# A change to a kernel

A Trainium2 kernel in Tile. Each change is traced through the code before it is run; then its result is given, and at the end why.

## The inputs

From the reference program:

~~~python
D_MODEL = 1024
BATCH = 1
SEQ = 256
DEPTH = 2
GRID_W = 64
CTX_LEN = 256
EPS = 1e-6
MIX_WIDTH = 1024
GMLP_CHUNK = 128
GMLP_GROUPS = 4
GMLP_GROUP_DIM = 128
GMLP_WIDTH = GMLP_GROUPS * GMLP_GROUP_DIM
HGRN_HEADS = 4
HGRN_EXPAND = 128
HGRN_HEAD_V = 128
HGRN_WIDTH = HGRN_HEADS * HGRN_HEAD_V
EVEN_IN = 2 * GMLP_WIDTH + 5 * HGRN_WIDTH
GDN_HEADS = 4
GDN_HEAD_DIM = 128
GDN_WIDTH = GDN_HEADS * GDN_HEAD_DIM
GDN_CONV = 5
MLA_HEADS = 8
MLA_NOPE = 64
MLA_ROPE = 32
MLA_V = 64
MLA_Q_RANK = 256
MLA_KV_RANK = 128
MLA_WIDTH = MLA_HEADS * MLA_V
MLA_SCALE = (MLA_NOPE + MLA_ROPE) ** -0.5
ODD_IN = 4 * GDN_WIDTH + 4 * GDN_HEADS + MLA_Q_RANK + MLA_KV_RANK + MLA_ROPE
ROPE_THETA = 10000.0
ATTN_BLOCK = 128
SCAN_CHUNK = 64
N_GROUPS = 4
EXPERTS_PER_GROUP = 8
N_EXPERTS = N_GROUPS * EXPERTS_PER_GROUP
TOP_K = 2
EXPERT_FF = 512
MOE_BLOCK = 256
kernel_name = 'hybrid_gmlp_hgrn2_gdn_mla_hmoe_trunk'
~~~

The reference program's inputs, by name, type and shape:

~~~text
x: float32 [1, 256, 1024]
c: float32 [1, 1024]
ctx: float32 [1, 256, 1024]
c_ctx: float32 [1024]
ada_w: float32 [2, 1024, 6144]
ada_b: float32 [2, 6144]
norm_mix_w: float32 [2, 1024]
norm_ffn_w: float32 [2, 1024]
even_w_in: float32 [1, 1024, 3584]
even_w_out: float32 [1, 1024, 1024]
gmlp_norm_w: float32 [1, 512]
gmlp_ws: float32 [1, 4, 128, 128]
gmlp_bs: float32 [1, 4, 128]
hgrn_lb_logits: float32 [2, 3, 512]
hgrn_norm_w: float32 [1, 512]
odd_w_in: float32 [1, 1024, 2480]
odd_w_out: float32 [1, 1024, 1024]
gdn_conv_w: float32 [1, 5, 1536]
gdn_a_log: float32 [1, 2, 4]
gdn_dt_bias: float32 [1, 2, 4]
gdn_norm_w: float32 [1, 128]
mla_q_norm_w: float32 [1, 256]
mla_wq_up: float32 [1, 256, 768]
mla_kv_norm_w: float32 [1, 128]
mla_wkv_up: float32 [1, 128, 1024]
mla_qk_norm_q: float32 [1, 96]
mla_qk_norm_k: float32 [1, 96]
router_group_w: float32 [2, 1024, 4]
router_group_b: float32 [2, 4]
router_expert_w: float32 [2, 1024, 32]
router_expert_b: float32 [2, 32]
moe_w_gate: float32 [2, 32, 1024, 512]
moe_w_up: float32 [2, 32, 1024, 512]
moe_w_down: float32 [2, 32, 512, 1024]
~~~

## The kernel

This version passes the check below. Parts that the changes do not touch are left out, as marked.

~~~python
from contextlib import ExitStack
import numpy as np
import concourse.bass as bass
import concourse.tile as tile
from concourse import mybir
from concourse.bass import ds
import concourse._compat as _compat
def _warn_once_fixed(msg, *args, **kwargs):
    kwargs.pop("level", None)
    pass
_compat.warn_once_per_call_stack = _warn_once_fixed
_compat.log.warn_once_per_call_stack = _warn_once_fixed
# ... lines 13 to 15 left out
except Exception:
    pass
# ... lines 18 to 21 left out
I32 = mybir.dt.int32
U8 = mybir.dt.uint8
AF = mybir.ActivationFunctionType
OP = mybir.AluOpType
AX = mybir.AxisListType
PSUM = bass.MemoryType.PSUM
D = 1024
NE = 32
FF = 512
CAP = 64
GRP = 4
# ... lines 33 to 38 stand in the diff
    return ap.bitcast(F32)
def interleave(gens, others):
    gens, others = list(gens), list(others)
    while gens:
        gens = [g for g in gens if next(g, 0) is None]
        others = [g for g in others if next(g, 0) is None]
class Trunk:
    def __init__(self, tc, ins, out, nw=12):
        self.tc = tc
        self.nc = tc.nc
        self.ins = ins
# ... lines 50 to 56 left out
    def consts(self, pool):
# ... lines 58 to 61 left out
        self.ident = pool.tile([128, 128], F32, name="c_ident")
        nc.vector.tensor_scalar(self.ident, it, 0.0, None, op0=OP.is_equal)
# ... lines 64 to 68 left out
        self.slotrow = pool.tile([128, GRP, CAP], F32, name="c_srow")
        nc.gpsimd.iota(self.slotrow, pattern=[[0, GRP], [1, CAP]], base=1, channel_multiplier=0,
                       allow_small_or_imprecise_dtypes=True)
        self.slotp = pool.tile([128, 1], F32, name="c_slotp")
# ... lines 73 to 87 left out
    def wload(self, src, shape):
        w = self.wpool.tile([128, 2048], F32, name="w")
        v = w
        if len(shape) == 3:
            v = w[:, 0:shape[1] * shape[2]].rearrange("p (a b) -> p a b", a=shape[1])
        self.nc.sync.dma_start(v, src)
        return v
    def split(self, src):
        nc = self.nc
        hi = self.whpool.tile([128, 1024], F32R, name="wh", bufs=2)
        n = src.shape[1] * src.shape[2]
        lo = self.whpool.tile([128, 1024], F32R, name="wl", bufs=2)
        hv, lv = [x[:, 0:n].rearrange("p (a b) -> p a b", a=src.shape[1]) for x in (hi, lo)]
        nc.scalar.activation(hv, src, AF.Copy)
        self.lo_eng[0].tensor_tensor(lv, src, f32(hv), op=OP.subtract)
        self.lo_eng = self.lo_eng[1:] + self.lo_eng[:1]
        return hv, lv
    def mm3(self, ps, a, b, start, stop):
        mm = self.nc.tensor.matmul
        mm(ps, a[0], b[0], start=start, stop=False)
        mm(ps, a[0], b[1], start=False, stop=False)
        mm(ps, a[1], b[0], start=False, stop=stop)
    def eload(self, src, shape):
        n = len(self.epools)
        p, name = self.epools[self.ecount % n]
        self.ecount += 1
# ... lines 114 to 139 stand in the diff
        nc = self.nc
        g4, e32 = lg[:, t, 0:4], lg[:, t, 4:36].rearrange("p (g e) -> p g e", g=4)
        mg = pool.tile([128, 1], F32, name="r_mg", bufs=2)
        nc.vector.tensor_reduce(mg, g4, axis=AX.X, op=OP.max)
        a = e32[:, :, :, None].to_broadcast([128, 4, 8, 8])
        b = e32[:, :, None, :].to_broadcast([128, 4, 8, 8])
        gt = pool.tile([128, 4, 8, 8], F32, name="r_gt", bufs=2)
        eq = pool.tile([128, 4, 8, 8], F32, name="r_eq", bufs=2)
        nc.vector.tensor_tensor(eq, b, a, op=OP.is_equal)
        sg = pool.tile([128, 4], F32, name="r_sg", bufs=2)
        nc.vector.scalar_tensor_tensor(sg, g4, mg, self.desc[:, 4:8], op0=OP.is_equal, op1=OP.mult)
        nc.vector.tensor_tensor(gt, b, a, op=OP.is_gt)
        rg = pool.tile([128, 1], F32, name="r_rg", bufs=2)
        nc.vector.tensor_reduce(rg, sg, axis=AX.X, op=OP.max)
        nc.vector.tensor_tensor(eq, eq, self.tie[:, None].to_broadcast([128, 4, 8, 8]), op=OP.mult)
        nc.vector.tensor_scalar(ohg[:, t], sg, rg, None, op0=OP.is_equal)
        nc.vector.tensor_add(gt, gt, eq)
        nc.vector.tensor_reduce(rank[:, t], gt, axis=AX.X, op=OP.add)
        nc.vector.scalar_tensor_tensor(selb[:, t].rearrange("p (g e) -> p g e", g=4), rank[:, t], 1.5,
                                       ohg[:, t, :, None].to_broadcast([128, 4, 8]), op0=OP.is_lt, op1=OP.mult)
        for i, tt in enumerate(before):
            nc.tensor.matmul(pr[:, 32 * t:32 * t + 32], self.ones_bf, selb[:, tt], start=(i == 0), stop=False)
        nc.tensor.matmul(pr[:, 32 * t:32 * t + 32], self.tri_bf, selb[:, t], start=not before, stop=True)
    def route_end(self, NT, lg, ohg, rank, selb, pr, keep, pool, psum):
        nc = self.nc
        pos, whl, counts, posT = keep
# ... lines 166 to 168 left out
        nc.vector.scalar_tensor_tensor(pos, pr[:, 0:NT * 32].rearrange("p (t e) -> p t e", t=NT), 1.0, selb, op0=OP.add,
                                       op1=OP.mult)
        nc.vector.tensor_copy(counts, cnt)
        ptp = psum.tile([128, 512], F32, name="mx", bufs=2)
# ... lines 173 to 175 left out
    def route_weights(self, NT, lg, ohg, rank, whl, pool):
# ... lines 177 to 179 left out
        tmp = pool.tile([128, 512], F32, name="tm", bufs=2)
        parts = [tmp[:, 32 * NT * k:32 * NT * (k + 1)].rearrange("p (t g e) -> p t g e", t=NT, g=4) for k in range(4)]
        oh, m = [], []
        for k in range(2):
            o = parts[k]
            for t in range(NT):
                nc.vector.scalar_tensor_tensor(o[:, t], rank[:, t], float(k), ohg[:, t, :, None].to_broadcast([128, 4, 8]),
                                               op0=OP.is_equal, op1=OP.mult)
            v = parts[2 + k]
            nc.vector.tensor_tensor(v, o, e32, op=OP.mult)
            x = pool.tile([128, NT], F32, name=f"r_m{k}")
            nc.vector.tensor_reduce(x, v.rearrange("p t g e -> p t (g e)"), axis=AX.X, op=OP.add)
            oh.append(o)
            m.append(x)
# ... lines 194 to 197 left out
        nc.vector.tensor_tensor(eg, g4, mg[:, :, None].to_broadcast([128, NT, 4]), op=OP.subtract)
# ... lines 199 to 203 left out
        nc.vector.tensor_reduce(pg, eg, axis=AX.X, op=OP.add)
        nc.vector.scalar_tensor_tensor(pg, d, 1.0, pg, op0=OP.add, op1=OP.mult)
        nc.vector.reciprocal(pg, pg)
        w2 = pool.tile([128, NT], F32, name="r_w2")
        nc.vector.tensor_mul(w2, pg, d)
        wt, wt2 = parts[2:]
        nc.vector.tensor_tensor(wt, oh[0], pg[:, :, None, None].to_broadcast(sh), op=OP.mult)
        nc.vector.tensor_tensor(wt2, oh[1], w2[:, :, None, None].to_broadcast(sh), op=OP.mult)
        nc.vector.tensor_add(wt, wt, wt2)
# ... lines 213 to 347 stand in the diff
        nc.vector.tensor_reduce(v, f32(S).rearrange("p (s t) -> p s t", s=2), axis=AX.X, op=OP.add)
        m = self.mp.tile([128, 8, GRP * CAP], F32, name="xT", bufs=2)
        m = m.rearrange("p c n -> p (c n)")[:, :D]
        nc.scalar.activation(m, mx5[0], AF.Copy, scale=v[:, 0:1])
# ... lines 352 to 399 stand in the diff
        self.overflow(l, NT, h2h, h2l, pos, whl, ov, first, x_sb, mx5)
    def overflow_list(self, NT, counts, pool):
        nc = self.nc
        KB = NT * 128 // CAP
        thr = pool.tile([128, KB], F32, name="ov_thr")
        nc.gpsimd.iota(thr, pattern=[[CAP, KB]], base=CAP, channel_multiplier=0, allow_small_or_imprecise_dtypes=True)
        cmp = pool.tile([128, 512], F32, name="tm", bufs=2)[:, :32 * KB].rearrange("p (e k) -> p e k", k=KB)
        nc.vector.tensor_tensor(cmp, counts[:, :, None].to_broadcast([128, 32, KB]),
                                thr[:, None, :].to_broadcast([128, 32, KB]), op=OP.is_gt)
        ext = pool.tile([128, 32], F32, name="ov_ext")
        nc.vector.tensor_reduce(ext, cmp, axis=AX.X, op=OP.add)
        tot = pool.tile([128, 1], F32, name="ov_tot")
        nc.vector.tensor_reduce(tot, ext, axis=AX.X, op=OP.add)
        nxi = pool.tile([128, 1], I32, name="ov_nxi")
        nc.vector.tensor_copy(nxi, tot)
        return ext, nxi
    def running_sum(self, ext, pool):
        nc = self.nc
        cum = ext
        for s in (1, 2, 4, 8, 16):
            c2 = pool.tile([128, 32], F32, name="ov_cum2", bufs=2)
            nc.vector.tensor_copy(c2[:, 0:s], cum[:, 0:s])
            nc.vector.tensor_add(c2[:, s:], cum[:, s:], cum[:, :32 - s])
            cum = c2
        return cum
    def overflow_block(self, i, NT, ext, cum, pos, whl, pool, out):
        nc = self.nc
        oh = pool.tile([128, 32], F32, name="ov_oh", bufs=2)
        be = pool.tile([128, 2], F32, name="ov_be", bufs=2)
        jk = pool.tile([128, NT, 32], F32, name="ov_jk", bufs=2)
        ei, px, wx = out
        nc.vector.tensor_scalar(oh, cum, float(i), None, op0=OP.is_le)
        nc.vector.tensor_reduce(be[:, 0:1], oh, axis=AX.X, op=OP.add)
        nc.vector.tensor_mul(oh, oh, ext)
        nc.vector.tensor_reduce(be[:, 1:2], oh, axis=AX.X, op=OP.add)
        nc.vector.tensor_scalar(be[:, 1:2], be[:, 1:2], -float(CAP), float(CAP * (i + 1)), op0=OP.mult, op1=OP.add)
        nc.vector.tensor_scalar(ei, be[:, 0:1], 31.0, None, op0=OP.min)
        nc.vector.tensor_scalar(oh, self.erow, be[:, 0:1], None, op0=OP.is_equal)
        ohb = oh[:, None, :].to_broadcast([128, NT, 32])
        nc.vector.tensor_tensor(jk, pos, ohb, op=OP.mult)
        nc.vector.tensor_reduce(px, jk, axis=AX.X, op=OP.add)
        nc.vector.tensor_scalar(px, px, be[:, 1:2], None, op0=OP.subtract)
# ... lines 442 to 464 stand in the diff
        MAXB = 2 * NT * 128 // CAP
        n_blk = nc.values_load(nxi[0:1, 0:1], min_val=0, max_val=MAXB)
        with tc.If(n_blk > first):
            cum = self.running_sum(ext, mp)
            ei = mp.tile([128, MAXB], I32, name="ov_ei")
            px = mp.tile([128, NT, MAXB], F32, name="ov_px")
            wx = mp.tile([128, NT, 2, MAXB], F32, name="ov_wx")
            for i in range(first, MAXB):
                self.overflow_block(i, NT, ext, cum, pos, whl, mp, (ei[:, i:i + 1], px[:, :, i], wx[:, :, :, i]))
            with tc.For_i(first, n_blk, 1) as i:
                e = nc.sync.value_load(ei[0:1, ds(i, 1)], min_val=0, max_val=31)
                W, = self.load_experts(l, [e])
                pc = mp.tile([128, NT], F32, name="ov_pc")
# ... lines 478 to 484 stand in the diff
        nc.gpsimd.tensor_tensor(out, out, self.mhalf[:, 0:1].to_broadcast(list(out.shape)), op=OP.pow)
    def early(self, pool, psum):
        nc = self.nc
        w8 = self.w8
        pw = psum.tile([128, 32], F32, name="ada", bufs=1)
        nc.tensor.transpose(pw, w8, self.ident[0:32, 0:32])
        self.mixw = pool.tile([128, 2, 8], F32, name="k_mixw")
        nc.vector.tensor_copy(self.mixw.rearrange("p l c -> p (l c)"), pw[:, 0:16])
        self.mixb = pool.tile([128, 2, 8], F32, name="k_mixb")
        nc.vector.tensor_copy(self.mixb[:, 0], pw[:, 16:24])
        nc.vector.tensor_scalar_add(self.mixb[:, 1], pw[:, 24:32], 1.0)
        self.m0 = pool.tile([128, 2, 2, 8], F32, name="k_m0")
        self.tri = []
        for n, op in (("U", OP.is_ge), ("L", OP.is_le), ("Us", OP.is_gt), ("Ls", OP.is_lt)):
            t = pool.tile([128, 128], F32R, name="o_" + n)
            nc.vector.tensor_scalar(t, self.iota, 0.0, None, op0=op)
            self.tri.append(t)
# ... lines 502 to 510 left out
        nc.vector.tensor_scalar(self.bm[:, 1], self.bm[:, 1], bp, None, op0=OP.is_equal)
    def ada_dma(self, l, n, c):
        r = slice(2048 * n, 2048 * n + 2048)
# ... lines 514 to 523 left out
        ps = psum.tile([128, 128], F32, name="ada", bufs=1)
# ... lines 525 to 532 left out
        pt = psum.tile([128, 2, 2, 32], F32, name="ada", bufs=1)
# ... lines 534 to 545 left out
        ps = self.ada_ps
# ... lines 547 to 556 left out
    def cond_consts(self, pool):
        nc = self.nc
        cc = pool.tile([128, 2, 8], F32, name="k_cc")
# ... lines 560 to 571 left out
    def colvecs(self, ada, m_shift, m_scale, norm_w, pool, name, ns):
        nc = self.nc
        B = pool.tile([128, ns, 8], F32, name=name + "B")
        A = pool.tile([128, ns, 8], F32, name=name + "A")
# ... lines 576 to 586 left out
    def ffn_mods(self, l, NS, ada, dram, pool, psum):
        nc = self.nc
        A, B = self.ffc[l] = self.colvecs(ada, 3, 4, self.ins["norm_ffn_w"][l], pool, f"f{l}", NS)
# ... lines 590 to 594 left out
        R = 16 * NS
        ps = psum.tile([128, 512], F32, name="ada", bufs=1)
# ... lines 597 to 610 left out
    def norm_T(self, xt, hT, pool, ptile, mods, ahead, inplace=False):
        nc = self.nc
        NS = len(xt) // 2
# ... lines 614 to 629 left out
        def chunk(c2):
            A, B = mods(c2)
# ... lines 632 to 649 left out
    def mix_mods(self, l, r, pool, psum):
        nc = self.nc
        pt = psum.tile([128, 4, 4, 32], F32, name="ada", bufs=1)
        for c in range(4):
            nc.tensor.transpose(pt[:, c].rearrange("p j s -> p (j s)"), r[:, c * 128:(c + 1) * 128], self.ident)
        pt = pt.rearrange("p c j s -> p j c s")
        w = self.mixw[:, l]
        A = pool.tile([128, 2, 8], F32, name=f"mA{l}")
        B = pool.tile([128, 2, 8], F32, name=f"mB{l}")
# ... lines 659 to 666 left out
        self.M, self.Ml, self.C, self.Cl = [], [], [], []
# ... lines 668 to 707 left out
    def win_dma(self, wv, c0, n=512):
        return [self.wload(wv[:, 4 * h:4 * h + 4, c0:c0 + n], [128, 4, n]) for h in range(2)]
    def proj_blocks(self, hT, W, tiles, acc, n=512, fill=None, before=None):
        ps = {}
# ... lines 712 to 725 left out
    def proj_T(self, hT, W, acc, T, fill=None):
        ps = {}
# ... lines 728 to 750 left out
        ps = psum.tile([128, 512], F32, name="mx", bufs=2)
# ... lines 752 to 758 left out
    def cat_transpose(self, src, dst, psum, bufs=2, name="mx"):
        nc = self.nc
        pt = psum.tile([128, 4, 128], F32, name=name, bufs=bufs)
# ... lines 762 to 766 left out
        pt = psum.tile([128, 4, 128], F32, name=name, bufs=bufs)
# ... lines 768 to 775 left out
    def hgrn(self, qT, kk, lfh, lfl, V, sgw, recT, ylast, pool, epool, psum):
# ... lines 777 to 815 left out
                ps = psum.tile([128, 4, 128], F32, name="mx", bufs=2)
# ... lines 817 to 864 left out
        def outp(t, y=None):
            O = psum.tile([128, 4, 128], F32, name="o", bufs=1)
# ... lines 867 to 873 left out
            last = y is not None
# ... lines 875 to 896 left out
        def head(t, first=False):
# ... lines 898 to 916 left out
    def even_mixer(self, ada, cat, S, fill, mods):
        nc, tc, ins = self.nc, self.tc, self.ins
        NT = 4
        mixT = self.mixT
        with tc.tile_pool(reuse_waits="tile", name="ev", bufs=1) as keep:
# ... lines 922 to 927 left out
            with tc.tile_pool(reuse_waits="tile", name="evh", bufs=1) as hTp, \
                    tc.tile_pool(reuse_waits="tile", name="evps", bufs=1, space=PSUM) as psum, ExitStack() as pst:
# ... lines 930 to 934 left out
                with self.xst:
                    xp, xt = self.xin
                    chunk = self.norm_T(xt, hT, xp, lambda i: psum.tile([128, 2, 256], F32, name="mx", bufs=2), mods, 2, True)
                    pz = self.proj_blocks(hT, S["z0"], range(NT), acc, before=chunk)
                    ws = xp.tile([128, 4, 128], F32, name="ws_in")
                    nc.sync.dma_start(ws, ins["gmlp_ws"][0].rearrange("g p q -> p g q"))
                    pw = psum.tile([128, 4, 128], F32, name="mx", bufs=2)
# ... lines 942 to 946 left out
                    pb = psum.tile([128, 4, 128], F32, name="mx", bufs=2)
# ... lines 948 to 987 left out
            with tc.tile_pool(reuse_waits="tile", name="hg", bufs=1) as pool, tc.tile_pool(reuse_waits="tile", name="hgps", bufs=1, space=PSUM) as psum:
                with tc.tile_pool(reuse_waits="tile", name="hgc", bufs=1) as hc:
# ... lines 990 to 994 left out
    def even_stream(self, key, hh):
# ... lines 996 to 1000 left out
        c0 = {"z0": 0, "z1": 512, "f0": 2048, "f1": 2560, "q": 1024, "i": 1536, "g": 3072}[key]
# ... lines 1002 to 1005 left out
    def out_proj(self, NT, catT, W, mx2, x_sb, pool, psum, done, late):
        nc = self.nc
        for s in reversed(range(NT // 2)):
# ... lines 1009 to 1029 left out
            for i in range(2):
                t = 2 * s + i
                for h in range(2):
                    tm = pool.tile([128, 512], F32, name="otm", bufs=2)
                    nc.vector.tensor_mul(tm, ps[i, h], mx2[s][:, 512 * h:512 * h + 512])
                    xv = x_sb[:, t, 512 * h:512 * h + 512]
                    (nc.gpsimd if h else nc.vector).tensor_add(xv, xv, tm)
            done((2 * s, 2 * s + 1))
    def router_mods(self, l, NS, AB, pool, psum):
        nc = self.nc
        A, B = AB
# ... lines 1041 to 1055 left out
    def ffn_logits(self, t, x, rwA, cst, lg, pool, psum):
        nc = self.nc
        xT = pool.tile([128, 8, 128], F32, name="xTt", bufs=2)
        xc = x.rearrange("p (k c) -> p c k", c=8)
        for c4 in range(2):
            ps = psum.tile([128, 4, 128], F32, name="mx", bufs=2)
# ... lines 1062 to 1117 left out
    def odd_mixer(self, ada, x_sb, x_done, S):
        nc, tc, ins = self.nc, self.tc, self.ins
        NT = 4
        held = ExitStack()
        keep = held.enter_context(tc.tile_pool(reuse_waits="tile", name="od", bufs=1, side="right"))
# ... lines 1123 to 1140 left out
        hp = xst.enter_context(tc.tile_pool(reuse_waits="tile", name="odh", bufs=1, side="right"))
        psum = xst.enter_context(tc.tile_pool(reuse_waits="tile", name="odps", bufs=1, space=PSUM))
        hT = [hp.tile([128, 8, 512], F32R, name=f"hT{i}") for i in range(2)]
        with tc.tile_pool(reuse_waits="tile", name="odx", bufs=1) as xp:
# ... lines 1145 to 1154 left out
        pc = psum.tile([128, 12, 8], F32, name="mx", bufs=2)
# ... lines 1156 to 1197 left out
                pt = psum.tile([128, 4, 128], F32, name="mx", bufs=2)
# ... lines 1199 to 1209 left out
        def conv(kind, w0, pa):
            ns = 1 if kind == "q" else 2
            T = 256 * ns
# ... lines 1213 to 1247 left out
                    kk = psum.tile([128, 4, 128], F32, name="mx", bufs=2)
# ... lines 1249 to 1258 left out
                pt = psum.tile([128, 4, 128], F32, name="mx", bufs=2)
# ... lines 1260 to 1264 left out
                pt = psum.tile([128, 4, 128], F32, name="mx", bufs=2)
# ... lines 1266 to 1294 left out
        with tc.tile_pool(reuse_waits="tile", name="gd2", bufs=1, side="right") as p2, tc.tile_pool(reuse_waits="tile", name="mla", bufs=1) as mp, \
                tc.tile_pool(reuse_waits="tile", name="gdps", bufs=1, space=PSUM) as psum:
# ... lines 1297 to 1303 left out
            def inverses(ts):
                for c in range(4):
                    B = Ball[:, :, ts[0]:ts[0] + 2].rearrange("p d t h i -> p d (t h) i")[:, :, :, 32 * c:32 * c + 32]
                    nc.scalar.activation(B, B, AF.Copy, scale=bv[:, c:c + 1])
                return [self.gdn_inverse(d, t, Ball, XD, Xf, p2, psum) for t in ts for d in range(2)]
            with tc.tile_pool(reuse_waits="tile", name="mla1", bufs=1) as p1:
# ... lines 1310 to 1318 left out
            with tc.tile_pool(reuse_waits="tile", name="mla2", bufs=1) as p1:
# ... lines 1320 to 1331 left out
    def decay(self, lhs, msk, lacol, pool, psum, g, ps, rl):
        nc = self.nc
        r = []
        for i, x in enumerate(lacol):
            r.append(pool.tile([128, 512], x.dtype, name=rl[i], bufs=ps[1]))
# ... lines 1337 to 1339 left out
        ps = psum.tile([128, 512], F32, name=ps[0], bufs=2)
# ... lines 1341 to 1346 left out
    def gdn_decays(self, la, Ball, tri, keep, pool, psum):
        nc = self.nc
        U, L, Us, Ls = tri
# ... lines 1350 to 1365 left out
    def gdn_solve(self, Ball, XD, pool):
        nc = self.nc
        sy = pool.tile([128, 32, 32], F32, name="sys")
        xs = pool.tile([128, 32, 32], F32, name="xsy")
# ... lines 1370 to 1391 left out
    def gdn_inverse(self, d, t, Ball, XD, Xf, pool, psum):
        nc, bm = self.nc, self.bm
        O = Ball[:, d, t]
        eng = nc.gpsimd if d else nc.vector
        X = pool.tile([128, 4, 128], F32, name="iX", bufs=4)
# ... lines 1397 to 1399 left out
        pt = psum.tile([128, 4, 128], F32, name="mx", bufs=3)
# ... lines 1401 to 1405 left out
        pt = psum.tile([128, 4, 128], F32, name="mx", bufs=3)
# ... lines 1407 to 1411 left out
        src = X
        for it in range(3):
# ... lines 1414 to 1416 left out
            src = O if it == 2 else cur
# ... lines 1418 to 1421 left out
            pt = psum.tile([128, 4, 128], F32, name="mx", bufs=3)
# ... lines 1423 to 1426 left out
    def gdn_scan(self, k_tok, v_tok, kT, qT, rq, zs, beta, la, ee, Xf, tri, pool, psum):
        nc = self.nc
        U, L, Us, Ls = tri
# ... lines 1430 to 1432 left out
        def scan(d):
            S = None
            for step in range(4):
# ... lines 1436 to 1438 left out
                if S is None:
                    R = v_tok[:, t]
                else:
                    ps = psum.tile([128, 4, 128], F32, name="mx", bufs=3)
                    for h in range(4):
                        nc.tensor.matmul(ps[:, h], kT[:, h, tl], S[:, h], start=True, stop=True)
                    R = pool.tile([128, 4, 128], F32, name="R", bufs=2)
# ... lines 1446 to 1448 left out
                    Rb = pool.tile([128, 4, 128], F32, name="R", bufs=2) if S is None else R
# ... lines 1450 to 1471 left out
                    ps = psum.tile([128, 4, 128], F32, name="mx", bufs=3)
# ... lines 1473 to 1491 left out
                    ps = psum.tile([128, 4, 128], F32, name="mx", bufs=3)
# ... lines 1493 to 1545 left out
        nc, ins = self.nc, self.ins
# ... lines 1547 to 1556 left out
        pt = psum.tile([128, 4, 128], F32, name="at", bufs=2)
        wc = pool.tile([96, 3], F32, name="wc")
# ... lines 1559 to 1569 left out
                    ps = psum.tile([128, 512], F32, name="at", bufs=2)
# ... lines 1571 to 1578 left out
                ps = psum.tile([128, 4, 128], F32, name="at", bufs=2)
# ... lines 1580 to 1588 left out
                pt = psum.tile([128, 4, 128], F32, name="at", bufs=2)
# ... lines 1590 to 1605 left out
            ps = psum.tile([128, 512], F32, name="at", bufs=2)
# ... lines 1607 to 1637 left out
            y = pool.tile([128, 8, 64], F32, name="mo", bufs=1)
# ... lines 1639 to 1643 left out
    pos = np.arange(256)
# ... lines 1645 to 1654 left out
    M = np.zeros((128, 2, 8, 128), np.float32)
# ... lines 1656 to 1669 left out
def build(tc, ins, out):
    nc = tc.nc
    K = Trunk(tc, ins, out)
    top = ExitStack()
    cp = top.enter_context(tc.tile_pool(reuse_waits="tile", name="c", bufs=1))
    K.wpool = top.enter_context(tc.tile_pool(reuse_waits="tile", name="w", bufs=NW))
# ... lines 1676 to 1683 left out
    S = {}
# ... lines 1685 to 1689 left out
    held = ExitStack()
    K.mixT = held.enter_context(tc.tile_pool(reuse_waits="tile", name="cat", bufs=1, side="right")).tile(
# ... lines 1692 to 1696 left out
    xt, first = [], []
    for t in range(4):
        xt.append(xp.tile([128, D], F32, name="x", bufs=4))
        nc.sync.dma_start(xt[-1], ins["x" if t < 2 else "ctx"][0][(t % 2) * 128:(t % 2) * 128 + 128])
    K.xin = xp, xt
    first = [K.first_dma(0)]
# ... lines 1703 to 1707 left out
        S[key] = []
# ... lines 1709 to 1734 left out
    for l in range(2):
        NT = 4 - 2 * l
        NS = NT // 2
        xst = ExitStack()
        xp = xst.enter_context(tc.tile_pool(reuse_waits="tile", name="xs", bufs=1))
        x_sb = xp.tile([128, NT, D], F32, name="x_sb")
# ... lines 1741 to 1746 left out
        mx5 = [xp.tile([128, D], F32, name=f"mx5_{s}") for s in range(NS)]
        hst = ExitStack()
        hp = hst.enter_context(tc.tile_pool(reuse_waits="tile", name="h2", bufs=1))
        h2h = hp.tile([128, NT, 8, 128], F32R, name="h2h")
        h2l = hp.tile([128, NT, 8, 128], F32R, name="h2l")
        pos = hp.tile([128, NT, 32], F32, name="r_pos")
        whl = hp.tile([128, NT, 64], F32R, name="r_whl")
        counts = hp.tile([128, 32], F32, name="r_cnt")
# ... lines 1755 to 1757 left out
        posT = hp.tile([32, NT * 128], F32R, name="r_posT")
        with tc.tile_pool(reuse_waits="tile", name="po", bufs=1) as pp, tc.tile_pool(reuse_waits="tile", name="pops", bufs=1, space=PSUM) as pps:
# ... lines 1760 to 1786 left out
            wx = wst.enter_context(tc.tile_pool(reuse_waits="tile", name="wx", bufs=NX[l], side="right"))
# ... lines 1788 to 1799 left out
        with tc.tile_pool(reuse_waits="tile", name="mo", bufs=1) as K.mp, \
                tc.tile_pool(reuse_waits="tile", name="mops", bufs=1, space=PSUM) as K.mps:
# ... lines 1802 to 1831 left out
    ins = {n: nc.dram_tensor(n + "_in", a.shape, mybir.dt.from_np(a.dtype), kind="ExternalInput").ap()
           for n, a in arrays.items()}
# ... lines 1834 to 1838 left out
~~~

## The check

Each version is built for the chip and then run in the instruction-level simulator with its race detector on. The run must end, and the outputs must be finite and agree with the reference within bounds. A version can fail by a data race, a semaphore race, a deadlock, NaN or inf, wrong values, a read of memory that it has not written, or a refusal by the build. The simulator fills memory that was never written with NaN and refuses most reads of bytes that still belong to an earlier tile. Tile gives a tile its slot at its first write; tiles of one tag take their slots in the order in which the code first writes them, while other ready work may be reordered; a deadlock over slots is found when the kernel is built. The race detector takes semaphore waits and drains, with what follows from them, as order. Queue order serves between TensorE's matmuls and transposes, except in the row-tile case below; on another engine it does not order a compute instruction's write after an earlier compute instruction's read, whatever the distance. It also counts as data races, when nothing orders them, two engines on one PSUM bank and 32-partition quadrant, reads included; two matmuls from different row tiles of one tiling mode into one bank and quadrant; and two Pool instructions in which different Q7 cores both read or both write the same 16 partitions, the cores being counted from each operand's start partition. A wait on an engine's compute instruction covers its earlier compute instructions. Most reads of SBUF or PSUM bytes last written under another tensor's name are refused, padding included.

## Change 1, to the kernel above

~~~diff
--- before.py
+++ after.py
@@ -33,6 +33,7 @@
 NW = 5
 NX = (5, 9)
 NZ = (0, 0)
+EXTRA = 3
 ADA_STEPS = 2
 ADA_C = (8, 0, 1, 2, 3, 4, 5, 6, 7)
 def f32(ap):
@@ -114,26 +115,26 @@
         w = p.tile([128, 2048], F32, name=name)
         self.nc.sync.dma_start(w.rearrange("p (a b) -> p a b", a=shape[1]), src)
         return w.rearrange("p (a b) -> p a b", a=shape[1])
-    def expert_loads(self, l, es):
+    def gate_up_loads(self, l, e, out):
+        g = self.ins["moe_w_gate"][l, e].rearrange("(p c) f -> p c f", c=8)
+        u = self.ins["moe_w_up"][l, e].rearrange("(p c) f -> p c f", c=8)
+        for h in range(2):
+            out[0].append(self.eload(g[:, 4 * h:4 * h + 4], [128, 4, 512]))
+            yield
+            out[1].append(self.eload(u[:, 4 * h:4 * h + 4], [128, 4, 512]))
+            yield
+    def down_loads(self, l, es, outs):
+        for h in range(2):
+            for e, out in zip(es, outs):
+                d = self.ins["moe_w_down"][l, e].rearrange("(c p) f -> p c f", p=128)
+                out[2].append(self.eload(d[:, 2 * h:2 * h + 2], [128, 2, 1024]))
+                yield
+    def load_experts(self, l, es):
         out = [([], [], []) for e in es]
-        def loads():
-            for e, (G, U, W) in zip(es, out):
-                g = self.ins["moe_w_gate"][l, e].rearrange("(p c) f -> p c f", c=8)
-                u = self.ins["moe_w_up"][l, e].rearrange("(p c) f -> p c f", c=8)
-                for h in range(2):
-                    G.append(self.eload(g[:, 4 * h:4 * h + 4], [128, 4, 512]))
-                    yield
-                    U.append(self.eload(u[:, 4 * h:4 * h + 4], [128, 4, 512]))
-                    yield
-            for e, (G, U, W) in zip(es, out):
-                d = self.ins["moe_w_down"][l, e].rearrange("(c p) f -> p c f", p=128)
-                for h in range(2):
-                    W.append(self.eload(d[:, 2 * h:2 * h + 2], [128, 2, 1024]))
-                    yield
-        return out, loads()
-    def load_experts(self, l, es):
-        out, loads = self.expert_loads(l, es)
-        for _ in loads:
+        for e, o in zip(es, out):
+            for _ in self.gate_up_loads(l, e, o):
+                pass
+        for _ in self.down_loads(l, es, out):
             pass
         return out
     def route_tile(self, t, before, lg, ohg, rank, selb, pr, pool):
@@ -213,135 +214,128 @@
         wt = wt.rearrange("p t g e -> p t (g e)")
         nc.vector.tensor_copy(whl[:, :, 0:32], wt)
         nc.vector.tensor_tensor(whl[:, :, 32:64], wt, f32(whl[:, :, 0:32]), op=OP.subtract)
-    def gather(self, NT, h2h, h2l, whl, gt, ne, weights=None):
+    def gather(self, NT, h2h, h2l, gt, ne):
         nc = self.nc
         N = ne * CAP
-        R = whl.shape[2]
-        xT = self.mp.tile([128, 8, GRP * CAP], F32, name="xT", bufs=2)[:, :, :N]
-        for c2 in range(4):
-            ps = self.mps.tile([128, 512], F32, name="xg", bufs=1).rearrange("p (k n) -> p k n", k=2)
-            for k in range(2):
-                c = 2 * c2 + k
+        if ne == 1:
+            xT = self.mp.tile([128, 8, CAP], F32, name="xT1")
+        else:
+            xT = self.mp.tile([128, 8, GRP * CAP], F32, name="xT", bufs=2)
+        per = 512 // N
+        def part(c0):
+            ps = self.mps.tile([128, 512], F32, name="xg", bufs=1).rearrange("p (k n) -> p k n", k=per)
+            for k in range(per):
                 i = 0
                 for t in range(NT):
                     for src in (h2h, h2l):
-                        nc.tensor.matmul(ps[:, k, :N], src[:, t, c, :], gt[t], start=(i == 0),
-                                         stop=(i == 2 * NT - 1))
+                        nc.tensor.matmul(ps[:, k], src[:, t, c0 + k, :], gt[t], start=(i == 0), stop=(i == 2 * NT - 1))
                         i += 1
             if self.slot_mods is None:
-                nc.scalar.activation(xT[:, 2 * c2:2 * c2 + 2, :], ps[:, :, :N], AF.Copy)
+                nc.scalar.activation(xT[:, c0:c0 + per, :], ps, AF.Copy)
             else:
                 A, B = self.slot_mods
-                for k in range(2):
-                    c = 2 * c2 + k
-                    nc.vector.tensor_scalar(xT[:, c], ps[:, k, :N], A[:, 0, c:c + 1], B[:, 0, c:c + 1], op0=OP.mult, op1=OP.add)
-        if weights:
-            weights()
-        pw = self.mps.tile([128, 512], F32, name="mx", bufs=1)
-        for t in range(NT):
-            nc.tensor.matmul(pw[0:R, :N], whl[:, t, :], gt[t], start=(t == 0), stop=(t == NT - 1))
-        wrow = self.mp.tile([64, GRP * CAP], F32, name="wrow", bufs=2)[0:R, :N]
-        nc.scalar.activation(wrow, pw[0:R, :N], AF.Copy)
-        return xT, wrow
-    def slot_weights(self, wrow, slots, M, cols):
-        nc = self.nc
-        R = wrow.shape[0]
-        ptw = self.mps.tile([128, 512], F32, name="mx", bufs=1)
-        nc.tensor.transpose(ptw[:M, 0:R], wrow[:, slots:slots + M], self.ident[0:R, 0:R])
-        ws = self.mp.tile([128, 1], F32, name="ws", bufs=2)
-        wl = self.mp.tile([128, 64], F32, name="wl", bufs=2)
-        nc.vector.tensor_copy(wl[:M, 0:R], ptw[:M, 0:R])
-        for j, (a, b) in enumerate(cols):
-            r = slice(64 * j, 64 * j + 64)
-            nc.vector.tensor_add(ws[r], wl[r, a:a + 1], wl[r, b:b + 1])
-        return ws
-    def experts(self, pair_w, xT, slots, ws, posbc, NT, x_sb, mx5, last=False):
-        nc = self.nc
-        ne = len(pair_w)
-        M = ne * CAP
+                for k in range(per):
+                    c = c0 + k
+                    nc.vector.tensor_scalar(xT[:, c], ps[:, k], A[:, 0, c:c + 1], B[:, 0, c:c + 1], op0=OP.mult, op1=OP.add)
+        return xT, [lambda c0=c0: part(c0) for c0 in range(0, 8, per)]
+    def slot_weights(self, NT, gt, whl, M, cols):
+        nc = self.nc
+        R = whl.shape[2]
+        n = len(cols)
+        pw = self.mps.tile([128, 512], F32, name="mx", bufs=1).rearrange("p (n r) -> p n r", r=64)
+        for i in range(n):
+            for t in range(NT):
+                nc.tensor.matmul(pw[:M, i, 0:R], gt[t][:, i * M:(i + 1) * M], whl[:, t, :], start=(t == 0), stop=(t == NT - 1))
+        wl = self.mp.tile([128, 2, 64], F32, name="wl", bufs=2)
+        nc.vector.tensor_copy(wl[:M, 0:n, 0:R], pw[:M, 0:n, 0:R])
+        ws = self.mp.tile([128, 2], F32, name="ws", bufs=3)
+        for i in range(n):
+            for j, (a, b) in enumerate(cols[i]):
+                r = slice(64 * j, 64 * j + 64)
+                nc.vector.tensor_add(ws[r, i:i + 1], wl[r, i, a:a + 1], wl[r, i, b:b + 1])
+        return [ws[:, i:i + 1] for i in range(n)]
+    def unit(self, W, xT, slots, ws, posbc, NT, x_sb, mx5, last=False):
+        nc = self.nc
         T = NT * 128
-        S = self.mp.tile([128, 512], F32R, name="S", bufs=2)
-        nc.vector.tensor_scalar(S[:M, :T], posbc, self.slotp[:M], None, op0=OP.is_equal)
-        a = self.mp.tile([128, 512], F32, name="a", bufs=2)
-        def hidden(j):
-            G, U, _ = pair_w[j]
+        u = {}
+        def hidden(j, hooks=()):
+            if "a" not in u:
+                u["a"] = self.mp.tile([128, 512], F32, name="a", bufs=2)
+            a, (G, U, _) = u["a"], W()[j]
             gu = self.mps.tile([128, 512], F32, name="gu", bufs=2)
-            g, u = gu[64 * j:64 * j + 64], gu[64 - 64 * j:128 - 64 * j]
-            xs = xT[:, :, slots + j * CAP:slots + (j + 1) * CAP]
+            g, v = gu[64 * j:64 * j + 64], gu[64 - 64 * j:128 - 64 * j]
+            xs = xT()[:, :, slots + j * CAP:slots + (j + 1) * CAP]
+            hooks = dict(hooks)
             for c in range(8):
                 nc.tensor.matmul(g, xs[:, c, :], G[c // 4][:, c % 4, :], start=(c == 0), stop=(c == 7))
-                nc.tensor.matmul(u, xs[:, c, :], U[c // 4][:, c % 4, :], start=(c == 0), stop=(c == 7))
-            sg = self.mp.tile([128, 512], F32, name="sg", bufs=1)
-            nc.scalar.activation(sg[64 * j:64 * j + 64], g, AF.Silu)
-            nc.vector.tensor_mul(a[64 * j:64 * j + 64], sg[64 * j:64 * j + 64], u)
-        def hidden_T(r):
-            n = r.stop - r.start
+                nc.tensor.matmul(v, xs[:, c, :], U[c // 4][:, c % 4, :], start=(c == 0), stop=(c == 7))
+                if c == 7:
+                    sg = self.mp.tile([128, 512], F32, name="sg", bufs=1)
+                    nc.scalar.activation(sg[64 * j:64 * j + 64], g, AF.Silu)
+                    nc.vector.tensor_mul(a[64 * j:64 * j + 64], sg[64 * j:64 * j + 64], v)
+                for f in hooks.get(c, ()):
+                    f()
+        def places():
+            M = len(W()) * CAP
+            p = posbc()
+            S = u["S"] = self.mp.tile([128, 512], F32R, name="S", bufs=2)
+            nc.vector.tensor_scalar(S[:M, :T], p, self.slotp[:M], None, op0=OP.is_equal)
+        def turn():
+            M = len(W()) * CAP
             pt = self.mps.tile([128, 512], F32, name="mx", bufs=1)
             for c in range(4):
-                nc.tensor.transpose(pt[:, c * n:(c + 1) * n], a[r, c * 128:(c + 1) * 128], self.ident[r, r])
-            aT = self.mp.tile([128, 4, M], F32, name="aT", bufs=2)[:, :, :n]
-            nc.vector.tensor_copy(aT, pt[:, :4 * n].rearrange("p (c m) -> p c m", c=4))
-            return aT
-        def down(j, aT, y, h, c):
-            nc.tensor.matmul(y[64 * j:64 * j + 64], aT[:, c], pair_w[j][2][c // 2][:, c % 2, 512 * h:512 * h + 512],
-                             start=(c == 0), stop=(c == 3))
-        ys, py, mz = [], [], mx5
-        if last:
-            if len(mx5) == 2:
-                mz = self.slot_mx5(S, mx5)
-            hidden(0)
-            aT = hidden_T(slice(0, 64))
-            hidden(1)
-            py = [self.mps.tile([128, 512], F32, name="y", bufs=2) for h in range(2)]
-            for j in range(2):
+                nc.tensor.transpose(pt[:, c * M:(c + 1) * M], u["a"][:M, c * 128:(c + 1) * 128], self.ident[:M, :M])
+            aT = u["aT"] = self.mp.tile([128, 4, M], F32, name="aT", bufs=2)
+            nc.vector.tensor_copy(aT, pt[:, :4 * M].rearrange("p (c m) -> p c m", c=4))
+        def down():
+            ne = len(W())
+            M = ne * CAP
+            mz = mx5
+            if last and len(mx5) == 2:
+                mz = self.slot_mx5(u["S"], mx5)
+            y = [self.mps.tile([128, 512], F32, name="y", bufs=2) for h in range(2)]
+            for cc in range(2):
                 for h in range(2):
-                    for c in range(4):
-                        down(j, aT, py[h], h, c)
-                if not j:
-                    aT = hidden_T(slice(64, 128))
-        else:
-            for j in range(ne):
-                hidden(j)
-            aT = hidden_T(slice(0, M))
-        for h in range(2):
-            if last:
-                y = py[h]
-            else:
-                y = self.mps.tile([128, 512], F32, name="y", bufs=2)
-                for c in range(4):
-                    for j in range(ne):
-                        down(j, aT[:, :, 64 * j:64 * j + 64], y, h, c)
-            yh = self.mp.tile([128, 512], F32R, name=f"yh{h}", bufs=1)
-            yl = self.mp.tile([128, 512], F32R, name=f"yl{h}", bufs=1)
-            if len(mz) == 1:
-                yv = self.mp.tile([128, 512], F32, name="tm", bufs=2)
-                nc.vector.scalar_tensor_tensor(yv[:M], y[:M], ws[:M], mz[0][:M, 512 * h:512 * h + 512], op0=OP.mult,
-                                               op1=OP.mult)
-                nc.scalar.activation(yh[:M], yv[:M], AF.Copy)
-                (nc.vector if last else nc.gpsimd).tensor_tensor(yl[:M], yv[:M], f32(yh[:M]), op=OP.subtract)
-            else:
-                nc.scalar.activation(yh[:M], y[:M], AF.Copy, scale=ws[:M])
-                nc.vector.scalar_tensor_tensor(yl[:M], y[:M], ws[:M], f32(yh[:M]), op0=OP.mult, op1=OP.subtract)
-            ys.append((yh, yl))
-        i = 0
-        for t in range(NT):
-            s = S[:M, t * 128:(t + 1) * 128]
-            for h, (yh, yl) in enumerate(ys):
-                p = self.mps.tile([128, 512], F32, name="gu" if last and i % 4 > 1 else "sc", bufs=2)
-                nc.tensor.matmul(p, s, yh[:M], start=True, stop=False)
-                nc.tensor.matmul(p, s, yl[:M], start=False, stop=True)
-                xv = x_sb[:, t, 512 * h:512 * h + 512]
-                if len(mz) == 2:
-                    tm = self.mp.tile([128, 512], F32, name="tm", bufs=2)
-                    nc.vector.tensor_mul(tm, p, mx5[t // 2][:, 512 * h:512 * h + 512])
-                    (nc.gpsimd if h else nc.vector).tensor_add(xv, xv, tm)
-                elif last and i % 4 == 2:
-                    tm = self.mp.tile([128, 512], F32, name="a", bufs=2)
-                    nc.scalar.activation(tm, p, AF.Copy)
-                    nc.gpsimd.tensor_add(xv, xv, tm)
+                    for c in (2 * cc, 2 * cc + 1):
+                        for j in range(ne):
+                            r = slice(64 * j, 64 * j + 64)
+                            nc.tensor.matmul(y[h][r], u["aT"][:, c, r], W()[j][2][cc][:, c % 2, 512 * h:512 * h + 512],
+                                             start=(c == 0), stop=(c == 3))
+            w = ws()[:M]
+            ys = []
+            for h in range(2):
+                yh = self.mp.tile([128, 512], F32R, name=f"yh{h}", bufs=1)
+                yl = self.mp.tile([128, 512], F32R, name=f"yl{h}", bufs=1)
+                if len(mz) == 1:
+                    yv = self.mp.tile([128, 512], F32, name="tm", bufs=2)
+                    nc.vector.scalar_tensor_tensor(yv[:M], y[h][:M], w, mz[0][:M, 512 * h:512 * h + 512], op0=OP.mult,
+                                                   op1=OP.mult)
+                    nc.scalar.activation(yh[:M], yv[:M], AF.Copy)
+                    (nc.vector if last else nc.gpsimd).tensor_tensor(yl[:M], yv[:M], f32(yh[:M]), op=OP.subtract)
                 else:
-                    nc.vector.tensor_add(xv, xv, p)
-                i += 1
+                    nc.scalar.activation(yh[:M], y[h][:M], AF.Copy, scale=w)
+                    nc.vector.scalar_tensor_tensor(yl[:M], y[h][:M], w, f32(yh[:M]), op0=OP.mult, op1=OP.subtract)
+                ys.append((yh, yl))
+            def scatter(t):
+                for h, (yh, yl) in enumerate(ys):
+                    i = 2 * t + h
+                    s = u["S"][:M, t * 128:(t + 1) * 128]
+                    p = self.mps.tile([128, 512], F32, name="gu" if last and i % 4 > 1 else "sc", bufs=2)
+                    nc.tensor.matmul(p, s, yh[:M], start=True, stop=False)
+                    nc.tensor.matmul(p, s, yl[:M], start=False, stop=True)
+                    xv = x_sb[:, t, 512 * h:512 * h + 512]
+                    if len(mz) == 2:
+                        tm = self.mp.tile([128, 512], F32, name="tm", bufs=2)
+                        nc.vector.tensor_mul(tm, p, mx5[t // 2][:, 512 * h:512 * h + 512])
+                        (nc.gpsimd if h else nc.vector).tensor_add(xv, xv, tm)
+                    elif last and i % 4 == 2:
+                        tm = self.mp.tile([128, 512], F32, name="a", bufs=2)
+                        nc.scalar.activation(tm, p, AF.Copy)
+                        nc.gpsimd.tensor_add(xv, xv, tm)
+                    else:
+                        nc.vector.tensor_add(xv, xv, p)
+            return [lambda t=t: scatter(t) for t in range(NT)]
+        return hidden, places, turn, down
     def slot_mx5(self, S, mx5):
         nc = self.nc
         v = self.mp.tile([128, 2], F32, name="sv")
@@ -352,48 +346,103 @@
         nc.vector.scalar_tensor_tensor(m, mx5[1], v[:, 1:2], m, op0=OP.mult, op1=OP.add)
         return [m]
     def moe_weights(self, l):
-        self.W, self.seq = {}, []
-        for e in range(0, NE, 2):
-            (self.W[e], self.W[e + 1]), loads = self.expert_loads(l, [e, e + 1])
-            self.seq.append(loads)
-        self.ahead = (x for loads in self.seq for x in loads)
+        first = 1 - l
+        self.W = [[([], [], []) for _ in range(2)] for _ in range(NE // 2)]
+        es = [(2 * p, 2 * p + 1) for p in range(NE // 2)]
+        if first:
+            self.W.insert(EXTRA, [([], [], [])])
+            es.insert(EXTRA, None)
+        def loads():
+            for k in range(len(es)):
+                if es[k] is None:
+                    es[k] = (self.extra(),)
+                yield from self.gate_up_loads(l, es[k][0], self.W[k][0])
+                if k:
+                    yield from self.down_loads(l, es[k - 1], self.W[k - 1])
+                if len(es[k]) == 2:
+                    yield from self.gate_up_loads(l, es[k][1], self.W[k][1])
+            yield from self.down_loads(l, es[-1], self.W[-1])
+        self.ahead = loads()
         for _ in range(len(self.epools)):
             next(self.ahead)
     def moe(self, l, NT, h2h, h2l, pos, whl, counts, weights, first, posT, x_sb, mx5, early):
         nc, tc = self.nc, self.tc
         T = NT * 128
-        W, seq = self.W, self.seq
-        for g in range(NE // GRP):
+        xTs, wss = {}, {}
+        def group(g):
             gt = []
             for t in range(NT):
                 x = self.mp.tile([128, GRP, CAP], F32R, name="gt", bufs=4)
                 nc.vector.tensor_tensor(x, self.slotrow, pos[:, t, g * GRP:(g + 1) * GRP, None]
                                         .to_broadcast([128, GRP, CAP]), op=OP.is_equal)
                 gt.append(x.rearrange("p a b -> p (a b)"))
-            xT, wrow = self.gather(NT, h2h, h2l, whl, gt, GRP, None if g else weights)
-            if g == 0:
-                ov = self.overflow_list(NT, counts, self.mp)
-                if first:
-                    ei = self.mp.tile([128, 1], I32, name="ov_e0")
-                    px = self.mp.tile([128, NT], F32, name="ov_p0")
-                    wx = self.mp.tile([128, NT, 2], F32, name="ov_w0")
-                    self.overflow_block(0, NT, ov[0], self.running_sum(ov[0], self.mp), pos, whl, self.mp, (ei, px, wx))
-                for p, loads in enumerate(seq):
-                    for _ in loads:
-                        pass
-                    if first and p == 2:
-                        e = nc.sync.value_load(ei[0:1, 0:1], min_val=0, max_val=31)
-                        WX, = self.load_experts(l, [e])
-            for p in range(GRP // 2):
-                e = g * GRP + 2 * p
-                pb = self.mps.tile([128, 512], F32, name="mx", bufs=1)
-                sr = self.mp.tile([32, 2, CAP], F32R, name="sr", bufs=2)
-                nc.gpsimd.tensor_copy(sr, self.ident[0:32, e:e + 2, None].to_broadcast([32, 2, CAP]))
-                nc.tensor.matmul(pb[:, :T], sr.rearrange("p a b -> p (a b)"), posT, start=True, stop=True)
-                ws = self.slot_weights(wrow, 2 * p * CAP, 2 * CAP, [(e, 32 + e), (e + 1, 33 + e)])
-                self.experts([W[e], W[e + 1]], xT, 2 * p * CAP, ws, pb[:, :T], NT, x_sb, mx5, e == NE - 2)
-                if first and e == 4:
-                    self.extra_block(WX, px, wx, NT, h2h, h2l, x_sb, mx5)
+            xTs[g], parts = self.gather(NT, h2h, h2l, gt, GRP)
+            def w():
+                e = [GRP * g + 2 * p for p in range(GRP // 2)]
+                wss[g] = self.slot_weights(NT, gt, whl, 2 * CAP, [[(i, 32 + i), (i + 1, 33 + i)] for i in e])
+            return parts + [w]
+        def places(e):
+            pb = self.mps.tile([128, 512], F32, name="mx", bufs=1)
+            sr = self.mp.tile([32, 2, CAP], F32R, name="sr", bufs=2)
+            nc.gpsimd.tensor_copy(sr, self.ident[0:32, e:e + 2, None].to_broadcast([32, 2, CAP]))
+            nc.tensor.matmul(pb[:, :T], sr.rearrange("p a b -> p (a b)"), posT, start=True, stop=True)
+            return pb[:, :T]
+        with tc.manual_schedule(engines={mybir.EngineType.PE}):
+            *parts, w0 = group(0)
+            for f in parts:
+                f()
+            weights()
+            ov = self.overflow_list(NT, counts, self.mp)
+            extra = None
+            if first:
+                ei = self.mp.tile([128, 1], I32, name="ov_e0")
+                px = self.mp.tile([128, NT], F32, name="ov_p0")
+                wx = self.mp.tile([128, NT, 2], F32, name="ov_w0")
+                self.overflow_block(0, NT, ov[0], self.running_sum(ov[0], self.mp), pos, whl, self.mp, (ei, px, wx))
+                self.extra = lambda: nc.sync.value_load(ei[0:1, 0:1], min_val=0, max_val=31)
+            for _ in self.ahead:
+                pass
+            units = []
+            for p in range(NE // 2):
+                g, i = p // 2, p % 2
+                units.append((p, self.unit(lambda k=len(units): self.W[k], lambda g=g: xTs[g], 2 * i * CAP,
+                                           lambda g=g, i=i: wss[g][i], lambda p=p: places(2 * p), NT, x_sb, mx5,
+                                           p == NE // 2 - 1)))
+                if first and len(units) == EXTRA:
+                    extra = self.extra_block(lambda: self.W[EXTRA], px, wx, NT, h2h, h2l, whl, x_sb, mx5)
+                    units.append((None, extra[1]))
+            scat, gath = [], []
+            def some(q, n=1):
+                for _ in range(min(n, len(q))):
+                    q.pop(0)()
+            before = None
+            for k, (p, (hidden, place, turn, down)) in enumerate(units):
+                if p is not None and p % 2 == 0 and p // 2 + 1 < NE // GRP:
+                    gath += group(p // 2 + 1)
+                if before:
+                    hidden(0, {3: [lambda: some(scat), before[1]], 7: [lambda: some(scat)]})
+                    before[2]()
+                    if extra and k == EXTRA - 1:
+                        some(extra[0], 9)
+                    if p is not None:
+                        some(gath)
+                    some(scat, 9)
+                    scat += before[3]()
+                else:
+                    hidden(0)
+                    w0()
+                    some(gath)
+                if p is None:
+                    some(scat)
+                else:
+                    some(gath, 1 if p % 2 == 0 else 9)
+                    lastp = [place] if k == len(units) - 1 else []
+                    hidden(1, {3: [lambda: some(scat)] + lastp, 7: [lambda: some(scat)]})
+                before = hidden, place, turn, down
+            some(scat, 9)
+            turn()
+            for f in down():
+                f()
         early()
         self.epools = self.epools[NW:]
         self.ecount = 0
@@ -442,23 +491,28 @@
         for k in range(2):
             nc.vector.tensor_tensor(jk, f32(whl[:, :, 32 * k:32 * k + 32]), ohb, op=OP.mult)
             nc.vector.tensor_reduce(wx[:, :, k], jk, axis=AX.X, op=OP.add)
-    def extra_block(self, W, px, wx, NT, h2h, h2l, x_sb, mx5):
+    def extra_block(self, W, px, wx, NT, h2h, h2l, whl, x_sb, mx5):
         nc, mp = self.nc, self.mp
         T = NT * 128
-        w2 = mp.tile([128, NT, 2], F32R, name="ov_w2")
-        nc.vector.tensor_copy(w2, wx)
-        gt = []
-        pb = self.mps.tile([128, 512], F32, name="mx", bufs=1)
-        for t in range(NT):
-            x = mp.tile([128, GRP, CAP], F32R, name="gt", bufs=4)
-            nc.vector.tensor_scalar(x[:, 0], self.slotrow[:, 0], px[:, t:t + 1], None, op0=OP.is_equal)
-            gt.append(x[:, 0])
-            nc.tensor.transpose(pb[0:64, t * 128:(t + 1) * 128], px[:, t:t + 1].to_broadcast([128, 64]), self.ident)
-        S = mp.tile([128, 512], F32, name="ov_S")
-        nc.scalar.activation(S[0:64, :T], pb[0:64, :T], AF.Copy)
-        xT, wrow = self.gather(NT, h2h, h2l, w2, gt, 1)
-        ws = self.slot_weights(wrow, 0, CAP, [(0, 1)])
-        self.experts([W], xT, 0, ws, S[0:64, :T], NT, x_sb, mx5)
+        have = {}
+        def prepare():
+            w2 = mp.tile([128, NT, 2], F32R, name="ov_w2")
+            nc.vector.tensor_copy(w2, wx)
+            gt = []
+            for t in range(NT):
+                x = mp.tile([128, CAP], F32R, name="gt1", bufs=4)
+                nc.vector.tensor_scalar(x, self.slotrow[:, 0], px[:, t:t + 1], None, op0=OP.is_equal)
+                gt.append(x)
+            have["xT"], parts = self.gather(NT, h2h, h2l, gt, 1)
+            for f in parts:
+                f()
+            have["ws"], = self.slot_weights(NT, gt, w2, CAP, [[(0, 1)]])
+        def places():
+            pb = self.mps.tile([128, 512], F32, name="mx", bufs=1)
+            for t in range(NT):
+                nc.tensor.transpose(pb[0:64, t * 128:(t + 1) * 128], px[:, t:t + 1].to_broadcast([128, 64]), self.ident)
+            return pb[0:64, :T]
+        return [prepare], self.unit(W, lambda: have["xT"], 0, lambda: have["ws"], places, NT, x_sb, mx5)
     def overflow(self, l, NT, h2h, h2l, pos, whl, ov, first, x_sb, mx5):
         nc, tc, mp = self.nc, self.tc, self.mp
         ext, nxi = ov
@@ -478,7 +532,13 @@
                 nc.vector.tensor_copy(pc, px[:, :, ds(i, 1)].rearrange("p t o -> p (t o)"))
                 wc = mp.tile([128, NT, 2], F32, name="ov_wc")
                 nc.vector.tensor_copy(wc, wx[:, :, :, ds(i, 1)].rearrange("p t k o -> p t (k o)"))
-                self.extra_block(W, pc, wc, NT, h2h, h2l, x_sb, mx5)
+                parts, (hidden, places, turn, down) = self.extra_block(lambda: [W], pc, wc, NT, h2h, h2l, whl, x_sb, mx5)
+                parts[0]()
+                hidden(0)
+                places()
+                turn()
+                for f in down():
+                    f()
     def rsqrt(self, out, ss, n):
         nc = self.nc
         nc.vector.tensor_scalar(out, ss, 1.0 / n, 1e-6, op0=OP.mult, op1=OP.add)
~~~

### Trace

1. Diff, in order.
 - `EXTRA = 3` is new.
 - Loads split into `gate_up_loads` and `down_loads`, same `eload` slots, new order.
 - `gather`: tag `xT1` for one expert, `per = 512 // N`, parts returned as closures on PSUM tag `xg`.
 - `slot_weights`: `gt` is now stationary and `whl` moving, tag `mx`; `wl` is [128,2,64], `ws` is [128,2] with 3 buffers; `wrow` goes.
 - `experts` becomes `unit`, with closures over tags `a`, `gu`, `sg`, `S`, `aT`, `y`, `yh`, `yl`, `sc`, `tm`.
 - `moe_weights` inserts a one-expert entry at index 3.
 - `moe` runs a software pipeline under `tc.manual_schedule(engines={mybir.EngineType.PE})`.
 - `extra_block` uses `gt1`, drops `ov_S`; `overflow` calls the closures in a row.

2. Load order against use. Can a fixed PE order and the rotating slots block each other? Loads at index k are: gate/up of expert 0, down of k-1, gate/up of expert 1. PE at k: `hidden(0)`, `before[2]()`, `before[3]()` which reads down of k-1, then `hidden(1)`. Gate/up alternate G[0],U[0],G[1],U[1], used as `c // 4`. Down loads go h outer, e inner; `down` runs cc outer. Around the extra: k=3 loads gate/up(extra), down(2); k=4 loads gate/up(6), down(extra), gate/up(7). PE uses them in just that order, so the oldest slot is always freed first.

3. Could the prefetch reach `self.extra()` before it is set? Loads before the None entry: 8 at k=0..1 (gate/up 0, then gate/up 1), then by index totals 8, 20, 32. The prefetch takes `len(self.epools)`. Each entry is 2048 fp32 = 8 KiB per partition, and about 208 KiB is usable, so at most 26 entries fit; 26 < 32. `self.extra` is assigned before `for _ in self.ahead`. Its `value_load` needs `ei`, made on VectorE from `counts`, with no later PE work behind it.

4. Indices. Units: p=0,1,2 take k=0,1,2; `len(units) == EXTRA` appends the extra at 3; p=3 takes k=4; p=15 takes k=16. `self.W.insert(EXTRA, ...)` gives the same numbering. In layer 1 there is no insert and `extra` is None. The closures bind k, g, i and p by default arguments, and the loop's `place` does not overwrite `places`.

5. `gt`, 4 buffers, NT=4 in layer 0. At k=0 `group(1)` is traced before `w0()`, which still reads group 0's tiles. Does that cycle? The new `gt` write waits on VectorE for the release after `w0`. PE order is `hidden(0)`, `w0()`, then the first part reading the new `gt`. `hidden(0)` needs only xT 0 and weights; VectorE's `a` product and the `wl` copy are ready work that need not follow the blocked write. So no cycle forms. Later: group 2 starts at k=2, after group 1's `w` at k=1 (`some(gath, 9)`).

6. Gather counts. Each group gives 4 parts plus w = 5. k=0 pops 2, k=1 pops 1 then 2. Group 2: k=2 pops 2, k=3 (extra) none, k=4 pops 1 then 2; unit p=4 at k=5 reads `xTs[2]` and finds it whole. At the end p=14 starts no group, as 7+1 is not below 8. `xT` (2 buffers): xT 2 takes xT 0's slot, last read by `hidden(1)` at k=1, before the first part at k=2. `slot_mx5` takes another turn in the final `down`, on xT 6's slot, which is dead.

7. `S`, `yh`, `yl`. Layer 0 gives 4 scatters per unit: two popped in `hidden(1)`, one at c=3 and one at c=7 of the next `hidden(0)`, and `some(scat, 9)` stands before every `before[3]()`. New `S` is made at c=3 while one old `S` is live: 2 buffers suffice. `yh`/`yl` with one buffer are rewritten only after all older scatters on PE. The extra gives `some(scat)` at k=3 and the rest drains at k=4. The last `S` at `hidden(1)` c=3 stands beside unit 14's only.

8. `a`, `aT`, `ws`. `a` of k is written in `hidden(0)`; `a` of k-2 was transposed by `turn` at k-1, so two are live. `aT` of k-1 replaces that of k-3. `ws`: wss0, wss1 (k=1), extra (k=2), wss2 (k=4) on wss0's slot, whose last reader is `down` of p=1 at k=2. wss3 (k=6) follows `down` of p=3 at k=5. All closed by earlier PE or queue work.

9. `mx`, one bank, is shared by `pw`, `pb`, `pt`. Each is read by VectorE alone into `wl`, `S`, `aT`; none of those slots waits on a later PE instruction (steps 7, 8). Banks: xg 1, mx 1, gu 2, y 2, sc 2 = 8. They fit.

10. Accumulation. `pw[:M, i, 0:R]`: i=1 starts after i=0's last t. The Trainium skill's page on PSUM says `first_mm` clears bits, not data, so the finished columns stay. In `gu`, g and v alternate on partitions 0-63 and 64-127, separate quadrants; `y[h]` likewise per j. Scatters and places issued at c=3 go to `sc` and `mx`, other banks. For `xg` with per=8, each k finishes its 2*NT products before the next, 8×64 = 512 columns, one bank.

11. Values and written bytes. out rows of `pw` are slots i*128..i*128+127; j picks rows 64j, matching expert e+j and columns e+j, 32+e+j. Extra: M=64, R=2, `wl[:64,0:1,0:2]` written and columns 0, 1 read; only rows 0-63 of `ws`, `a`, `S`, `aT` are read. Its `pb[0:64]` now goes straight to VectorE as the one PSUM input of `tensor_scalar`, legal. `w0()` follows `weights()`, so `whl` is written. F32R meets F32R, fp32 meets fp32.

12. Row tiles: K=32 in `places` and K=64 in the extra start at partition 0; each bank's former tile is evacuated before reuse. The old `slice(64, 128)` transpose is gone. The last unit's `gu` and `a` reuse in `scatter` comes after `turn()`.

13. Space: `xT1` +2 KiB, `gt1` +1 KiB, `wl` +0.5 KiB; `wrow` -2 KiB, `ov_S` -2 KiB. There is no growth of note.

14. Nothing found. The riskiest access is the `gt` write of `group(1)` traced before `w0()`; it is closed by PE reaching `w0()` before any reader of the new tile. How the builder treats `manual_schedule` is not printed. The forecast is a pass.

Verdict before the run: it passes the check (chance of passing: 80 in 100).

### Result

The version passed the check. It also gave the right result on a Trainium2 chip.

## Why change 1 passed

A near version deadlocked:

~~~text
DeadlockException: Deadlock detected!
Tile gt_4390 (needed by I-4391, InstTensorScalarPtr from kernel.py::504) is waiting for a slot of tag 'gt' (without tag= or offset=, a tile's tag is its name) of pool 'mo' (bufs=4); all of that tag's slots are held by gt_4321, gt_4323, gt_4325, gt_4327.
Tile sr_5057 (needed by I-5058, InstTensorCopy from kernel.py::387) is waiting for a slot of tag 'sr' (without tag= or offset=, a tile's tag is its name) of pool 'mo' (bufs=2); all of that tag's slots are held by sr_4603, sr_4893.
[cut]
~~~

From that version to this one:

~~~diff
--- before.py
+++ after.py
@@ -501,7 +501,7 @@
             gt = []
             for t in range(NT):
-                x = mp.tile([128, GRP, CAP], F32R, name="gt", bufs=4)
-                nc.vector.tensor_scalar(x[:, 0], self.slotrow[:, 0], px[:, t:t + 1], None, op0=OP.is_equal)
-                gt.append(x[:, 0])
+                x = mp.tile([128, CAP], F32R, name="gt1", bufs=4)
+                nc.vector.tensor_scalar(x, self.slotrow[:, 0], px[:, t:t + 1], None, op0=OP.is_equal)
+                gt.append(x)
             have["xT"], parts = self.gather(NT, h2h, h2l, gt, 1)
             for f in parts:
~~~

The tightest place is the extra block's one-hot tiles. At k = 2 (p = 2) `gath += group(2)` first writes four `gt` tiles (NT = 4), filling all 4 buffers. The TensorE work that frees them comes later: `some(gath)` after `some(extra[0], 9)`, and group 2's `w`, which also reads them, at k = 4. Before those, `prepare` needs four tiles of its own for the gather matmuls. The line `x = mp.tile([128, CAP], F32R, name="gt1", bufs=4)` gives them their own slots.

In the near version this line read `name="gt"`. The message says `gt_4390` waits on a tag whose slots are held by `gt_4321, gt_4323, gt_4325, gt_4327`: likely group 2's four, with `gt_4390` likely the extra's first. TensorE in written order cannot pass `prepare` to reach their readers. The `sr_5057` wait is likely downstream.

Deciding rule: a slot is freed only after its tile's last reader, and that reader stood behind the waiting instruction. Code and message show it; how `tc.manual_schedule` fixes the order is not printed. In the kernel before the change the shared tag was harmless, since `extra_block` ran after its group's whole gather and before the next group's `gt` writes.

The trace in hindsight. The forecast was right. One clause of step 11 is false: it has only rows 0-63 of the extra's `aT` read, but `u["aT"][:, c, r]` reads columns 0-63 on all 128 partitions. The copy into `aT` writes all of them, so the conclusion holds. Step 3's "8 at k=0..1" is a slip, since those 8 loads are k = 0 alone; its totals 8, 20 and 32 are right. The other steps stand. Steps 2, 5 and 6 decided it: weight slots, `gt` between groups, and the gather counts, recounted as 2 then 3 pops for group 1 and 2, 0, 3 for group 2. The near miss was not traced: step 5 tests only group against group, and `gt1` appears only in steps 1 and 13, as a tag and 1 KiB. Step 6 holds the needed count, since group 2's tiles are open across the extra's k = 2 `prepare`. Step 14 names `group(1)` before `w0()` as riskiest; the near run points to the extra. The pass settles step 14's doubt on `manual_schedule` for this kernel. Step 3's bound stands in for the left-out `epools` lines.

To carry over. When a change interleaves two gathers in a fixed TensorE order, count for each tag the tiles still open at every first write, and check that the work freeing them is issued before the work that needs the new tile.
